# A change to a kernel

A Trainium2 kernel in raw Bass. Each change is traced through the code before it is run; then its result is given, and at the end why.

## The inputs

From the reference program:

~~~python
D_MODEL = 1024
BATCH = 1
SEQ = 512
DEPTH = 2
NORM_EPS = 1e-6
ROPE_BASE = 10000.0
RW_HEADS = 4
RW_HEAD_DIM = 64
RW_DIM = RW_HEADS * RW_HEAD_DIM
RW_DECAY_RANK = 32
RW_A_RANK = 32
RW_V_RANK = 32
RW_GATE_RANK = 64
RW_GN_EPS = 64e-5
RW_IN = 3 * RW_DIM + RW_DECAY_RANK + RW_A_RANK + RW_GATE_RANK
RET_HEADS = 4
RET_HEAD_DIM = 64
RET_DIM = RET_HEADS * RET_HEAD_DIM
RET_CHUNK = 128
RET_IN = 4 * RET_DIM
MLA_HEADS = 8
MLA_NOPE = 64
MLA_ROPE = 32
MLA_V = 64
MLA_Q_RANK = 384
MLA_KV_RANK = 256
MLA_DIM = MLA_HEADS * MLA_V
MLA_IN = MLA_Q_RANK + MLA_KV_RANK + MLA_ROPE
ATTN_BLOCK = 128
IN_DIM = RW_IN + RET_IN + MLA_IN
MIX_DIM = RW_DIM + RET_DIM + MLA_DIM
D_FF = -(-(8 * D_MODEL) // (3 * 256)) * 256
N_EVEN = (DEPTH + 1) // 2
N_ODD = DEPTH // 2
RG_WIDTH = D_MODEL
RG_HEADS = 8
RG_HEAD_DIM = RG_WIDTH // RG_HEADS
RG_CONV = 4
RG_C = 8.0
RG_CONV_LEFT = 2
SC_WIDTH = D_MODEL
SC_CONV = 3
SC_CONV_LEFT = 1
EVEN_IN = 2 * RG_WIDTH + 4 * SC_WIDTH
GLA_HEADS = 4
def setup_inputs(seed=0):
    out = dict(first_inputs(seed))
    for name, value in second_inputs(seed + 1).items():
        if name != "x":
            out[name + "_2"] = value
    return out
def setup_inputs(seed=0):
    import zlib
    import numpy as np
    out = dict(_drawn_inputs(seed))
    spreads = {}
    factors = {'rw_gn_b': 3.125,
     'rw_v0': 28.192,
     'mla_q_norm': 3.71,
     'rg_gate_b_2': 8.0,
     'rw_v1': 6.404,
     'rw_v2': 6.641}
    for name, (base, spread) in spreads.items():
        noise = np.random.default_rng([zlib.crc32(name.encode()), seed]).standard_normal(out[name].shape)
        drawn = base * np.exp(spread * noise) if base else spread * noise
        out[name] = jnp.asarray(drawn.astype(out[name].dtype))
    for name, factor in factors.items():
        out[name] = (out[name] * factor).astype(out[name].dtype)
    return out
~~~

## The kernel

This version passes the check below. Parts that the changes do not touch are left out, as marked.

~~~python
from contextlib import ExitStack
import numpy as np
import concourse.bass as bass
from concourse import mybir
ALU = mybir.AluOpType
ACT = mybir.ActivationFunctionType
F32 = mybir.dt.float32
F32R = mybir.dt.float32r
I32 = mybir.dt.int32
AX_X = mybir.AxisListType.X
P = 128
D = 1024
T = 512
NT = T // P
# ... lines 15 to 26 left out
MLA_H, MLA_NOPE, MLA_ROPE, MLA_V = 8, 64, 32, 64
MLA_QK = MLA_NOPE + MLA_ROPE
QT, KVT = 3, 2
Q_RANK, KV_RANK = QT * P, KVT * P
MLA_SCALE = MLA_QK ** -0.5
# ... lines 32 to 37 left out
SLOTS = 2
SLOT = 2048
# ... lines 40 to 262 left out
        self.sem, self.value = None, 0
    def up(self, sem):
        self.given[id(sem)] = self.given.get(id(sem), 0) + 1
        self.sem, self.value = sem, self.given[id(sem)]
        return sem
    def next(self, sem, n=1):
        self.seen[id(sem)] = self.seen.get(id(sem), 0) + n
        return self.seen[id(sem)]
def two_blocks(nc, x_in, pos_in, slabs_in, par_in, small_in, gates_in, con_in, out):
    with ExitStack() as ctx:
        def sb(name, shape, dt=F32):
            return ctx.enter_context(nc.sbuf_tensor(name, shape, dt))
        def sem(name):
            return ctx.enter_context(nc.semaphore(name))
# ... lines 277 to 282 left out
        ring_high_plain = nc.alloc_sbuf_tensor_at("ring_high_plain", [P, SLOTS, SLOT], F32, offset=high_at)
        ring_low_plain = nc.alloc_sbuf_tensor_at("ring_low_plain", [P, SLOTS, SLOT], F32, offset=low_at)
# ... lines 285 to 295 left out
        stat = sb("stat", [P, 4, MLA_H * NT])
# ... lines 297 to 303 left out
        def A(t, n=1):
            return arena[:, t:t + n, :]
# ... lines 306 to 309 left out
        def cst(name):
            o, n = CON[name]
            return con[:, o:o + n]
# ... lines 313 to 323 left out
        slab_loaded = [sem(f"slab_loaded{i}") for i in range(SLOTS)]
        psum_ready, act_released, dve_released = sem("psum_ready"), sem("act_released"), sem("dve_released")
        act_done, dve_done, pool_done = sem("act_done"), sem("dve_done"), sem("pool_done")
        released = {"act": act_released, "dve": dve_released}
# ... lines 328 to 344 left out
        shifted_ready = sem("shifted_ready")
        lora_ready = sem("lora_ready")
        latent_squares_ready = sem("latent_squares_ready")
        latent_ready = sem("latent_ready")
        krope_ready = sem("krope_ready")
# ... lines 350 to 355 stand in the diff
        decay_summed = sem("decay_summed")
        decays_ready = sem("decays_ready")
        scan_inputs_ready = sem("scan_inputs_ready")
        values_ready = sem("values_ready")
        r_decayed, k_decayed, k_carried = sem("r_decayed"), sem("k_decayed"), sem("k_carried")
# ... lines 361 to 390 left out
        split_index = {name: n for n, name in enumerate(split_slabs)}
# ... lines 392 to 405 left out
        def ring_tile(side, n):
            return side[:, n // 4, n % 4 * T:(n % 4 + 1) * T]
        def gla_t(hd, d, i):
            n = 3 * d + i
            return ring_tile(ring_high_plain, n) if hd % 3 == 2 else A((25, 47)[hd % 3] + n)[:, 0, :]
        def gv(j):
            return flat(8 + 2 * j, 2)
        def gla_state(hd, d, n):
            o = (d * 7 + n - 1) * 256
            if hd % 2:
                return flat(35, 7)[:, o:o + 256]
            return ring_low_plain[:, o // SLOT, o % SLOT:o % SLOT + 256]
# ... lines 418 to 429 stand in the diff
            return banks[book[key][0] % BANKS]
        def taken(key):
            _, who, count = book[key]
            return released[who], count
        block = ctx.enter_context(nc.Block())
        @block.tensor
        def _(pe):
            cnt = Count()
            def group(key, owner):
                n = len(order)
                if n >= BANKS:
                    _, who, count = book[order[n - BANKS]]
                    pe.wait_ge(released[who], count)
                owned[owner].append(key)
                book[key] = (n, owner, len(owned[owner]))
                order.append(key)
                return banks[n % BANKS]
            def split_slab(name):
                slab_group[slab_index[name]] = len(order)
                n = split_index[name]
                pe.wait_ge(slab_split, n + 1)
                return ring_high[:, n % SLOTS, :], ring_low[:, n % SLOTS, :]
# ... lines 452 to 455 left out
            def split_gemm(key, owner, weights, rights, step=None):
                b = group(key, owner)
# ... lines 458 to 468 left out
            def gemm(key, owner, out_rows, weights, rights, step=None, N=T):
                b = group(key, owner)
                for k, (w, r) in enumerate(zip(weights, rights)):
                    if step:
                        step(k)
                    mm = pe.matmul(b[out_rows, 0:N], w, r, start=(k == 0), stop=(k == len(weights) - 1))
                mm.then_inc(psum_ready, 1)
# ... lines 476 to 478 left out
            rows = slice(0, P)
# ... lines 480 to 489 left out
            def token_major(out, name, j, start, stop):
                high, low = split_slab(name)
                js = slice(j * P, (j + 1) * P)
# ... lines 493 to 515 left out
            def retention_rope(l):
                for i in range(4):
                    pe.wait_ge(*taken(("rqk", l, i)))
                    gemm(("rrot", l, i), "dve", rows, [cst("rot_ret")], [A(17 + i)[:, 0, :]])
            def low_rank(l, n, r):
                w = small[:, LORA + l * RW_DIM:LORA + (l + 1) * RW_DIM]
                for hp in range(2):
                    gemm(("z", l, n, hp), "act", rows, [w[r, hp * P:(hp + 1) * P]], [A(16)[r, 0, :]])
            def decay_and_rate(l):
                pe.wait_ge(lora_ready, cnt.next(lora_ready))
                low_rank(l, 0, slice(0, 32))
                low_rank(l, 1, slice(32, 64))
            def mla(l):
                q96, k96 = A(0, 8), A(31, 8)
# ... lines 530 to 533 left out
                for m in range(MLA_H // 2):
                    split_gemm(("q", l, m), "act", split_tiles(split_slab(f"q_nope{l}"), m * QT * P, QT), q_lat)
                for g in range(2):
                    pe.wait_ge(*taken(("qr", l, g)))
                    gemm(("qrot", l, g), "dve", rows, [cst("rot_mla")], [A(43 + g)[:, 0, :]])
                for m in range(MLA_H // 2):
                    split_gemm(("kn", l, m), "act", split_tiles(split_slab(f"kv_up{l}"), m * KVT * P, KVT), kv_lat,
                               parts_step if m == 0 else None)
                for j in range(NT):
                    v = split_slab(f"kv_up{l}")
                    b = group(("vt", l, j), "act")
                    for k in range(KVT):
                        ks = slice(MLA_H // 2 * KVT * P + k * T, MLA_H // 2 * KVT * P + (k + 1) * T)
                        mm = product(b[:, :], tuple(x[:, j * P:(j + 1) * P] for x in kv_lat[k]), (v[0][:, ks], v[1][:, ks]),
                                     k == 0, k == KVT - 1)
                    mm.then_inc(psum_ready, 1)
# ... lines 550 to 584 stand in the diff
                         [A(14 + k)[:, 0, :] for k in range(2)])
# ... lines 586 to 597 stand in the diff
                        gemm(("vgate", l, hp), "act", rows, [small[0:32, V2 + hp * P:V2 + (hp + 1) * P]],
                             [A(2)[0:32, 0, :]])
            def retention(l):
                for hp in range(2):
                    if hp == 0:
                        pe.wait_ge(ret_rope_ready, cnt.next(ret_rope_ready))
                    for j in range(NT):
                        for e in range(2):
                            r = slice(64 * e, 64 * e + 64)
                            gemm(("rs", l, 2 * hp + e, j), "dve", rows, [A(19 + hp)[r, 0, j * P:(j + 1) * P]],
                                 [A(17 + hp)[r, 0, j * P:T]], N=T - j * P)
                for hp in range(2):
                    b = group(("ry", l, hp), "act")
# ... lines 611 to 622 left out
                for hp in range(2):
                    pe.wait_ge(*taken(("ry", l, hp)))
                    gemm(("rss", l, hp), "act", rows, [cst("ones64")], [A(41 + hp)[:, 0, :]])
            def rwkv(l):
                pe.wait_ge(bonus_product_ready, cnt.next(bonus_product_ready))
                for hp in range(2):
                    gemm(("bonus", l, hp), "dve", rows, [cst("ones64")], [A(37 + hp)[:, 0, :]])
# ... lines 630 to 833 left out
                            split_gemm(("up", l, 0), "dve", split_tiles(both, DT * P, DT), fn_parts, parts_step)
# ... lines 835 to 919 left out
            def gla_scores(hd):
                pe.wait_ge(gla_inputs_ready, cnt.next(gla_inputs_ready))
                for d in range(2):
                    b = group(("gs", hd, d), "dve")
                    for j in range(NT):
                        js = slice(j * P, (j + 1) * P)
                        mm = pe.matmul(b[:, js], gla_t(hd, d, 2)[:, js], gla_t(hd, d, 1)[:, js], start=(j == 0), stop=(j == NT - 1))
                    mm.then_inc(psum_ready, 1)
                for d in range(2):
                    b = group(("gkt", hd, d), "act")
                    for j in range(NT):
                        js = slice(j * P, (j + 1) * P)
# ... lines 932 to 948 left out
            def gla_outputs(hd):
# ... lines 950 to 952 left out
                for eh in range(2):
                    b = group(("go", hd, eh), "act")
                    for j in range(NT):
                        js = slice(j * P, (j + 1) * P)
# ... lines 957 to 998 left out
        def _(act):
            cnt = Count()
            f = act.activation
            def copy_out(key, dst, rows=slice(0, P), n=T, scale=1.0, func=ACT.Copy):
                act.wait_ge(psum_ready, finished(key))
                b = bank(key)
                f(dst, b[rows, 0:n], func, scale=scale).then_inc(cnt.up(act_released), 1)
            def deviation(key, to, n, eps=0):
                act.wait_ge(psum_ready, finished(key))
                b = bank(key)
                f(to, b[:, :], ACT.Sqrt, bias=epsilon[:, eps:eps + 1],
                  scale=1.0 / n).then_inc(cnt.up(act_released), 1)
            splits = []
            def prepare(name, slabs=SLOTS):
                for n in range(len(splits), min(split_index[name] + slabs, len(split_slabs))):
                    slab, cols = plan[slab_index[split_slabs[n]]]
                    at = slab_index[slab]
                    act.wait_ge(slab_loaded[at % SLOTS], 16 * (at // SLOTS + 1))
                    if n >= SLOTS:
                        act.wait_ge(psum_ready, slab_group[slab_index[split_slabs[n - SLOTS]]] + 1)
                    f(ring_high[:, n % SLOTS, 0:cols], ring[:, at % SLOTS, 0:cols],
                      ACT.Copy).then_inc(cnt.up(slab_high_ready), 1)
                    splits.append(slab)
            def high(dst, src):
                f(R(dst), src, ACT.Copy).then_inc(cnt.up(high_ready), 1)
            def square_and_high(m, gain, dst):
# ... lines 1025 to 1027 left out
                f(R(dst), h[:, m, :], ACT.Copy, scale=gain).then_inc(cnt.up(high_ready), 1)
            def scaled_silu(key, dst):
                act.wait_ge(scaled_ready, cnt.next(scaled_ready))
                f(dst, bank(key)[:, :], ACT.Silu).then_inc(cnt.up(act_released), 1)
            act.wait_ge(epsilon_ready, cnt.next(epsilon_ready, 4))
            for l in range(DEPTH):
                if l == 0:
                    act.wait_ge(par_loaded, 16)
                    for m in range(DT):
                        act.wait_ge(x_loaded[m // 2], 16)
                        f(R(HN_HIGHS[m]), h[:, m, :], ACT.Copy, scale=pr(f"attn_norm{l}", m)).then_inc(cnt.up(high_ready), 1)
# ... lines 1039 to 1041 left out
                if l == 0:
                    for n in range(2):
# ... lines 1044 to 1046 left out
                        f(trig[:, 2 * n, :], trig[:, 2 * n, :], ACT.Sin, scale=0.5).then_inc(cnt.up(act_done), 1)
# ... lines 1048 to 1074 left out
                for n in range(2):
                    act.wait_ge(psum_ready, finished(("rv", l, n)))
                    b = bank(("rv", l, n))
                    for i in range(2):
                        ins = f(A(21 + n)[:, 0, i * 256:(i + 1) * 256], b[:, i * 256:(i + 1) * 256], ACT.Copy,
                                scale=rstd_token[:, 2 * n + i:2 * n + i + 1])
                        ins.then_inc(cnt.up(act_released if i else act_done), 1)
# ... lines 1082 to 1086 left out
                def both_heads(key, first, scale=1.0):
                    act.wait_ge(psum_ready, finished(key))
                    b = bank(key)
                    for n in range(2):
                        ins = f(A(first + n)[0:64, 0, :], b[64 * n:64 * n + 64, :], ACT.Copy, scale=scale)
                        ins.then_inc(cnt.up(act_released if n else act_done), 1)
                for g in range(2):
# ... lines 1094 to 1102 stand in the diff
                    copy_out(("vt", l, j), A(39 + j)[:, 0, :])
                act.wait_ge(krope_spread, cnt.next(krope_spread))
                for n, (dst, bias) in enumerate(((25, "w0"), (29, "a0"))):
                    for hp in range(2):
                        act.wait_ge(psum_ready, finished(("z", l, n, hp)))
# ... lines 1108 to 1126 stand in the diff
                act.wait_ge(decay_summed, cnt.next(decay_summed))
                f(A(33, 2), A(25, 2), ACT.Exp, scale=-HALF_E).then_inc(cnt.up(decays_ready), 1)
                f(A(35, 2), A(27, 2), ACT.Exp, scale=HALF_E).then_inc(cnt.up(decays_ready), 1)
                f(decay_end[:, :, :], A(27, 2).rearrange("p a (c t) -> p a c t", t=RW_CHUNK)[:, :, :, RW_CHUNK - 1],
                         ACT.Exp, scale=-HALF_E).then_inc(cnt.up(decays_ready), 1)
                act.wait_ge(cnt.sem, cnt.value)
                f(A(27, 2), A(27, 2), ACT.Exp, scale=-HALF_E).then_inc(cnt.up(decays_ready), 1)
                if l:
# ... lines 1135 to 1142 stand in the diff
                        b = bank(("vgate", l, hp))
                        f(A(hp)[:, 0, :], b[:, :], ACT.Sigmoid, bias=pr(f"v0{l}", hp)).then_inc(cnt.up(act_released), 1)
                for hp in range(2):
                    act.wait_ge(psum_ready, finished(("ry", l, hp)))
                    b = bank(("ry", l, hp))
                    f(A(39 + hp)[:, 0, :], b[:, :], ACT.Copy).then_inc(cnt.up(act_done), 1)
                    f(A(41 + hp)[:, 0, :], b[:, :], ACT.Square).then_inc(cnt.up(act_released), 1)
# ... lines 1150 to 1153 left out
                for n in range(4):
                    for hp in range(2):
# ... lines 1156 to 1158 left out
                        f(dst[:, :, hp * P:(hp + 1) * P], b[:, :].rearrange("p (j d) -> p j d", d=P),
                                     ACT.Copy).then_inc(cnt.up(act_released), 1)
                for e in range(2):
                    copy_out(("L", l, e), A(17 + e)[:, 0, :])
                act.wait_ge(mix_ret_ready, cnt.next(mix_ret_ready))
                for i in range(2):
                    copy_out(("z", l, 2, i), A(39 + i)[:, 0, :])
                for n in range(len(LEVELS)):
                    for e in range(2):
                        copy_out(("T1", l, n, e), A(49 + e)[:, 0, :])
                    if n < 2:
                        copy_out(("MV", l, n), A(35 + n)[:, 0, :])
                for hp in range(2):
                    for name, to in (("W", 25), ("U", 31)):
# ... lines 1173 to 1175 left out
                        f(dst[:, :, hp * P:(hp + 1) * P], b[:, :].rearrange("p (j d) -> p j d", d=P), ACT.Copy).then_inc(cnt.up(act_released), 1)
# ... lines 1177 to 1182 left out
                for s in range(2):
# ... lines 1184 to 1186 left out
                    f(dst[:, :, s, :], b[:, :].rearrange("p (j t) -> p j t", t=RW_CHUNK), ACT.Copy).then_inc(cnt.up(act_released), 1)
# ... lines 1188 to 1206 left out
                for half in range(2):
                    for j in range(half * FH, (half + 1) * FH):
                        prepare(f"gu{l}_{j}")
                        if l == 0 and j == 2:
                            act.wait_ge(lam_exp_ready, cnt.next(lam_exp_ready))
                            f(sp_t[:, 0, :], sp_t[:, 0, :], ACT.Exp, scale=-1.0).then_inc(cnt.up(lam_ready), 1)
# ... lines 1213 to 1222 left out
                for m in range(DT):
                    prepare(f"down{l}_{m}_1")
                    act.wait_ge(*taken(("down", l, m, 1)))
                    if l == DEPTH - 1:
                        if m >= 2:
                            act.wait_ge(gained_used, cnt.next(gained_used))
                        f(A(8 + m % 2)[:, 0, :], h[:, m, :], ACT.Square, scale=pr("final_norm", m)).then_inc(cnt.up(act_done), 1)
# ... lines 1230 to 1236 left out
            def recurrence(m):
                for d in range(2):
                    for g in range(2):
# ... lines 1240 to 1243 left out
                        f(A(26 + 2 * d + g)[:, 0, :], b[:, :], ACT.Sigmoid,
                                     bias=pr("gate_b", (d * 2 + g) * DT + m)).then_inc(cnt.up(act_released), 1)
                act.wait_ge(cnt.sem, cnt.value)
                for d in range(2):
                    r = A(26 + 2 * d)[:, 0, :]
                    f(A(48 + d)[:, 0, :], r, ACT.Tanh, scale=splus[:, d * DT + m:d * DT + m + 1]).then_inc(cnt.up(act_done), 1)
                    f(rg_a(d), r, ACT.Exp, scale=sp_t[:, 1, d * DT + m:d * DT + m + 1]).then_inc(cnt.up(act_done), 1)
# ... lines 1251 to 1285 left out
            for m in range(DT):
                act.wait_ge(residual_ready, cnt.next(residual_ready))
                f(R(HN_HIGHS[m]), h[:, m, :], ACT.Copy, scale=pr("odd_pre", m)).then_inc(cnt.up(high_ready), 1)
# ... lines 1289 to 1293 left out
            def gla_logs(hd):
                for d in range(2):
                    act.wait_ge(gla_min_ready, cnt.next(gla_min_ready))
                    z = gla_t(hd, d, 1)
                    f(z, z, ACT.Exp, scale=-1.0).then_inc(cnt.up(act_done), 1)
                    act.wait_ge(cnt.sem, cnt.value)
                    f(z, z, ACT.Ln, bias=1.0).then_inc(cnt.up(gla_log_ready), 1)
# ... lines 1301 to 1309 left out
            for n in range(4):
# ... lines 1311 to 1317 left out
                for jj in range(2):
# ... lines 1319 to 1321 left out
                    for i in range(2):
                        ins = f(dst[:, i, n * 256:(n + 1) * 256], b[:, i * 256:(i + 1) * 256], ACT.Copy,
                                scale=rstd_token[:, 2 * jj + i:2 * jj + i + 1])
# ... lines 1325 to 1369 left out
        def _(dve):
            cnt = Count()
            tt, stt, ts, cp = dve.tensor_tensor, dve.scalar_tensor_tensor, dve.tensor_scalar, dve.tensor_copy
            MUL, ADD, SUB, MAX, MIN = ALU.mult, ALU.add, ALU.subtract, ALU.max, ALU.min
# ... lines 1374 to 1460 left out
            def recurrence_rates():
# ... lines 1462 to 1471 left out
                dve.reciprocal(splus[:, :], splus[:, :]).then_inc(cnt.up(dve_done), 1)
# ... lines 1473 to 1492 left out
            for l in range(DEPTH):
# ... lines 1494 to 1500 left out
                if l == 0:
# ... lines 1502 to 1509 left out
                    cp(posf, A(0)[:, 0, :].bitcast(I32)).then_inc(cnt.up(dve_done), 1)
                    dve.wait_ge(cnt.sem, cnt.value)
                    for n in range(2):
# ... lines 1513 to 1518 left out
                        ts(turns, turns, MAGIC, None, SUB).then_inc(cnt.up(dve_done), 1)
# ... lines 1520 to 1530 left out
                cp(stat[:, 0, 0:1], stat[:, 1, 0:1]).then_inc(cnt.up(rstd_token_ready), 1)
# ... lines 1532 to 1545 left out
                cp(stat[:, 0, 0:1], stat[:, 1, 0:1]).then_inc(cnt.up(shifted_ready), 1)
# ... lines 1547 to 1555 left out
                cp(stat[:, 0, 0:1], stat[:, 1, 0:1]).then_inc(cnt.up(krope_scaled), 1)
# ... lines 1557 to 1561 left out
                kr, tmp = A(30)[64:96, 0, :], A(5)[64:96, 0, :]
                tt(tmp, b[64:96, :], sin_m[64:96], MUL).then_inc(cnt.up(dve_released), 1)
                tt(kr, kr, cos_m[64:96], MUL).then_inc(cnt.up(dve_done), 1)
                dve.wait_ge(cnt.sem, cnt.value)
                tt(kr, kr, tmp, ADD).then_inc(cnt.up(krope_ready), 1)
# ... lines 1567 to 1585 left out
                for i in range(4):
                    dve.wait_ge(psum_ready, finished(("rrot", l, i)))
                    b = bank(("rrot", l, i))
                    x, tmp = A(17 + i)[:, 0, :], A(4 + i)[:, 0, :]
                    tt(tmp, b[:, :], sin_r, MUL).then_inc(cnt.up(dve_released), 1)
                    tt(x, x, cos_r, MUL).then_inc(cnt.up(dve_done), 1)
                    dve.wait_ge(cnt.sem, cnt.value)
                    tt(x, x, tmp, ADD).then_inc(cnt.up(ret_rope_ready if i == 3 else dve_done), 1)
                dve.wait_ge(cnt.sem, cnt.value)
                prepare(f"q_rope{l}")
                prepare(f"q_nope{l}")
                for g in range(2):
                    dve.wait_ge(psum_ready, finished(("qrot", l, g)))
                    b = bank(("qrot", l, g))
                    q, tmp = A(43 + g)[:, 0, :], A(45 + g)[:, 0, :]
                    tt(tmp, b[:, :], sin_m, MUL).then_inc(cnt.up(dve_released), 1)
                    tt(q, q, cos_m, MUL).then_inc(cnt.up(dve_done), 1)
# ... lines 1603 to 1640 stand in the diff
                    for hp in range(2):
                        dve.wait_ge(*taken(("kks", l, hp)))
                        ts(A(31 + hp)[:, 0, :], A(31 + hp)[:, 0, :], 1e-12, None, MAX).then_inc(cnt.up(dve_done), 1)
                    dve.wait_ge(cnt.sem, cnt.value)
                    for hp in range(2):
                        invert(("kks", l, hp), 31 + hp)
# ... lines 1647 to 1657 left out
                def decayed():
# ... lines 1659 to 1666 left out
                    for hp in range(2):
                        end = decay_end[:, hp, :, None].broadcast_to((P, NC, RW_CHUNK))
# ... lines 1669 to 1671 left out
                for hp in range(2):
                    off = 0
                    for j in range(NT):
                        n = T - j * P
                        for hd in (2 * hp, 2 * hp + 1):
# ... lines 1677 to 1679 left out
                            tt(dst, b[:, 0:n], con[:, o + hd * T:o + hd * T + n], MUL).then_inc(cnt.up(dve_released), 1)
# ... lines 1681 to 1693 left out
                for hp in range(2):
                    dve.wait_ge(psum_ready, finished(("bonus", l, hp)))
                    b = bank(("bonus", l, hp))
                    tt(A(37 + hp)[:, 0, :], b[:, :], v_(hp), MUL).then_inc(cnt.up(dve_released), 1)
# ... lines 1698 to 1703 left out
                for e in range(2):
                    dve.wait_ge(psum_ready, finished(("N", l, 1)))
                    b = bank(("N", l, e))
                    tt(eight(Xt[:, e, :]), eight(b[:, :]), own("own_upper_pair"), MUL).then_inc(cnt.up(dve_released), 1)
# ... lines 1708 to 1713 left out
                for e in range(2):
                    dve.wait_ge(psum_ready, finished(("M", l, 1)))
                    b = bank(("M", l, e))
                    tt(eight(A(51 + e)[:, 0, :]), eight(b[:, :]), own("own_upper_strict"), MUL).then_inc(cnt.up(dve_released), 1)
                for n in range(len(LEVELS)):
                    for e in range(2):
                        for which, M in (("Xt", Xt), ("X", X))[:1 if n == len(LEVELS) - 1 else 2]:
# ... lines 1721 to 1724 left out
                            tt(M[:, e, :], M[:, e, :], b[:, :], ADD).then_inc(cnt.up(dve_released), 1)
                state = flat(14, 3)
                dve.wait_ge(end_diagonal_ready, cnt.next(end_diagonal_ready))
                for n in range(2):
                    dve.wait_ge(psum_ready, finished(("G", l, 1)))
                    width = (NC - 1 + 1 - n) // 2 * P
                    tt(A(49 + n)[:, 0, 0:width], bank(("G", l, n))[:, 0:width], A(51 + n)[:, 0, 0:width],
                       ADD).then_inc(cnt.up(dve_released), 1)
                dve.wait_ge(cnt.sem, cnt.value)
                cp(stat[:, 0, 0:1], stat[:, 1, 0:1]).then_inc(cnt.up(transition_ready), 1)
                def own_scores(name, to):
                    for e in range(2):
                        dve.wait_ge(psum_ready, finished((name, l, 1)))
                        b = bank((name, l, e))
                        tt(eight(A(to + e)[:, 0, :]), eight(b[:, :]), own("own_upper"), MUL).then_inc(cnt.up(dve_released), 1)
                def read_keys():
                    r = A(10, 2).rearrange("p h (j s t) -> p (h j) s t", s=2, t=RW_CHUNK)
                    for s in range(2):
                        dve.wait_ge(psum_ready, finished(("read", l, 1)))
                        tt(r[:, :, s, :], r[:, :, s, :], eight(bank(("read", l, s))[:, :]), ADD).then_inc(cnt.up(dve_released), 1)
# ... lines 1745 to 1747 left out
                cp(state[:, P:2 * P], A(27)[:, 0, 0:P]).then_inc(cnt.up(state_ready), 1)
                own_scores("RB", 17)
                for c in range(1, NC - 1):
                    dve.wait_ge(psum_ready, finished(("st", l, c)))
                    new = state[:, (c + 1) * P:(c + 2) * P]
                    tt(new, bank(("st", l, c))[:, 0:P], A(27 + c % 2)[:, 0, c // 2 * P:(c // 2 + 1) * P],
                       ADD).then_inc(cnt.up(dve_released), 1)
                    dve.wait_ge(cnt.sem, cnt.value)
                    cp(stat[:, 0, 0:1], stat[:, 1, 0:1]).then_inc(cnt.up(state_ready), 1)
# ... lines 1757 to 1760 left out
                for hp in range(2):
# ... lines 1762 to 1764 left out
                    stt(y, b[:, :], -1.0 / RW_HD, y, MUL, ADD).then_inc(cnt.up(dve_released), 1)
# ... lines 1766 to 1781 left out
                for half in range(2):
                    for j in range(half * FH, (half + 1) * FH):
# ... lines 1784 to 1794 left out
                        tt(a, A(j % 2)[:, 0, :], b[:, :], MUL).then_inc(cnt.up(dve_released), 1)
# ... lines 1796 to 1902 left out
            cp(stat[:, 0, 0:1], stat[:, 1, 0:1]).then_inc(cnt.up(rstd_token_ready), 1)
            for m in range(8):
                dve.wait_ge(psum_ready, finished(("qk", m)))
                stt(A(m)[:, 0, :], bank(("qk", m))[:, :], P ** -0.5 if m < 4 else 1.0, rstd[:, :], MUL,
                    MUL).then_inc(cnt.up(dve_released), 1)
# ... lines 1908 to 1911 left out
            def gla_inputs(hd):
                for d in range(2):
# ... lines 1914 to 1917 left out
                    ts(z, b[:, :], pr("b_gate", d * GLA_H + hd), 0.0, ADD, MAX).then_inc(cnt.up(dve_released), 1)
                    dve.wait_ge(cnt.sem, cnt.value)
                    tt(z, z, g, SUB).then_inc(cnt.up(gla_min_ready), 1)
            def gla_cum(hd):
                for d in range(2):
                    dve.wait_ge(gla_log_ready, cnt.next(gla_log_ready))
                    g, z, cum = gla_t(hd, d, 0), gla_t(hd, d, 1), gla_t(hd, d, 2)
                    tt(cum, g, z, SUB).then_inc(cnt.up(dve_done), 1)
                    dve.wait_ge(cnt.sem, cnt.value)
                    step = slice(None) if d == 0 else slice(None, None, -1)
                    dve.tensor_tensor_scan(g[:, step], cst("carry"), cum[:, step], 0.0, MUL, ADD).then_inc(cnt.up(gla_cum_ready), 1)
# ... lines 1929 to 1941 left out
            def gla_states(hd):
# ... lines 1943 to 1949 left out
                tt(f4(pt), f4(b[:, :]), bc4("upper"), MUL).then_inc(cnt.up(dve_released), 1)
                dve.wait_ge(psum_ready, finished(("gs", hd, 1)))
                b = bank(("gs", hd, 1))
                tt(f4(backward), f4(b[:, :]), bc4("lower"), MUL).then_inc(cnt.up(dve_released), 1)
                dve.wait_ge(cnt.sem, cnt.value)
                tt(pt, pt, backward, ADD).then_inc(cnt.up(gla_pt_ready), 1)
                for parts in (GLA_PARTS[0:2], GLA_PARTS[2:4]):
# ... lines 1957 to 1963 left out
                    for step in sorted({step for steps in parts for step in steps}):
                        dve.wait_ge(cnt.sem, cnt.value)
                        for d in range(2):
# ... lines 1967 to 1973 left out
                            if last:
                                ins.then_inc(cnt.up(dve_released), 1)
# ... lines 1976 to 1978 left out
            def gla_gated(hd):
# ... lines 1980 to 1988 left out
                cp(stat[:, 0, 0:1], stat[:, 1, 0:1]).then_inc(cnt.up(gla_o_used), 1)
# ... lines 1990 to 2025 left out
        def _(pool):
            cnt = Count()
            total, sq = A(51)[:, 0, :], A(50)[:, 0, :]
            for m in range(DT):
                pool.wait_ge(x_loaded[m // 2], 16)
                if m:
                    pool.wait_ge(cnt.sem, cnt.value)
                    pool.tensor_tensor(sq, h[:, m, :], h[:, m, :], ALU.mult).then_inc(cnt.up(pool_done), 1)
                    pool.wait_ge(cnt.sem, cnt.value)
                    pool.tensor_tensor(total, total, sq, ALU.add).then_inc(
                        cnt.up(squares_summed if m == DT - 1 else pool_done), 1)
                else:
                    pool.tensor_tensor(total, h[:, m, :], h[:, m, :], ALU.mult).then_inc(cnt.up(pool_done), 1)
            pool.wait_ge(con_loaded, 16)
            for l in range(DEPTH):
                pool.wait_ge(krope_ready, cnt.next(krope_ready))
# ... lines 2042 to 2047 stand in the diff
                if l:
                    pool.tensor_tensor(first, first, v, ALU.subtract).then_inc(cnt.up(pool_done), 1)
                    pool.wait_ge(*taken(("vgate", l, 1)))
                    pool.wait_ge(cnt.sem, cnt.value)
                    pool.tensor_tensor(first, first, gate, ALU.mult).then_inc(cnt.up(pool_done), 1)
                    pool.wait_ge(cnt.sem, cnt.value)
                    pool.tensor_tensor(v, v, first, ALU.add).then_inc(cnt.up(values_ready), 1)
                else:
                    pool.tensor_copy(first, v).then_inc(cnt.up(values_ready), 1)
# ... lines 2057 to 2059 left out
                pool.tensor_tensor(A(12, 2), A(12, 2), A(35, 2), ALU.mult).then_inc(cnt.up(k_decayed), 1)
# ... lines 2061 to 2063 left out
                end = decay_end[:, :, :].rearrange("p a c -> p (a c)")[:, :, None].broadcast_to((P, 2 * NC, RW_CHUNK))
                pool.tensor_tensor(chunked(27), chunked(12), end, ALU.mult).then_inc(cnt.up(k_carried), 1)
                pool.wait_ge(cnt.sem, cnt.value)
                for n, b in enumerate(LEVELS):
                    mask = cst(f"lower_off{b}")[:, None, :].broadcast_to((P, NC, RW_CHUNK))
                    for e in range(2):
# ... lines 2070 to 2073 left out
                        pool.tensor_tensor(A(19 + e)[:, 0, :].rearrange("p (j t) -> p j t", t=RW_CHUNK),
                                           A(17 + e)[:, 0, :].rearrange("p (j t) -> p j t", t=RW_CHUNK), mask,
                                           ALU.mult).then_inc(cnt.up(lower_off_ready), 1)
                pool.wait_ge(psum_ready, finished(("MV", l, 1)))
                for n in range(2):
                    diagonal = A(51 + n)[:, 0, :].rearrange("p (j a d) -> p j a d", a=2, d=RW_HD)
                    eye = cst("ident_heads")[:, None, None, :].broadcast_to((P, NT, 2, RW_HD))
                    ends = decay_end[:, :, n::2].rearrange("p a j -> p j a")[:, :, :, None].broadcast_to((P, NT, 2, RW_HD))
                    pool.tensor_tensor(diagonal, eye, ends, ALU.mult).then_inc(cnt.up(end_diagonal_ready if n else pool_done), 1)
# ... lines 2083 to 2092 left out
        def _(sp):
# ... lines 2094 to 2097 left out
            for n, (name, cols) in enumerate(plan):
                if n >= SLOTS:
                    before = plan[n - SLOTS][0]
                    sp.wait_ge(slab_split, split_index[before] + 1)
                src = slabs_in[at:at + P * cols].rearrange("(p n) -> p n", p=P)
                sp.dma_start(ring[:, n % SLOTS, 0:cols], src).then_inc(slab_loaded[n % SLOTS], 16)
# ... lines 2104 to 2142 left out
~~~

## The check

Each version is built for the chip and then run in the instruction-level simulator with its race detector on. The run must end, and the outputs must be finite and agree with the reference within bounds. A version can fail by a data race, a semaphore race, a deadlock, NaN or inf, wrong values, a read of memory that it has not written, or a refusal by the build. The simulator fills memory that was never written with NaN and refuses most reads of bytes that still belong to an earlier tile.

## Change 1, to the kernel above

~~~diff
--- before.py
+++ after.py
@@ -350,6 +350,8 @@
         krope_spread = sem("krope_spread")
         qrope_ready = sem("qrope_ready")
         bias_ready = sem("bias_ready")
+        row_factor_ready = sem("row_factor_ready")
+        rows_scaled = sem("rows_scaled")
         ret_rope_ready = sem("ret_rope_ready")
         mix_ret_ready = sem("mix_ret_ready")
         kk_square_ready = sem("kk_square_ready")
@@ -418,12 +420,16 @@
         GLA_KT, GLA_PT, GLA_O, GLA_SQ, GLA_DEV = 31, 33, 42, 44, 46
         def gla_mix(m):
             return m // 2 + 4 * (m % 2)
-        T_OWNER = ("act", "dve", "act", "dve")
-        def probabilities(hd, i):
-            first, second = (hd - 1, 30 + hd) if hd else (51, 52)
-            if i == NT - 1:
-                return A(50 + hd % 3)[:, 0, :]
-            return A(second)[:, 0, 0:3 * P] if i == 2 else A(first)[:, 0, i * P:(2 * i + 1) * P]
+        T_OWNER = ("act", "dve", "dve", "act")
+        P_TILES = 6
+        def q_tile(hd):
+            return (hd + MLA_H // 2) % MLA_H
+        def probabilities(u):
+            return A(47 + u % P_TILES)[:, 0, 0:(u % NT + 1) * P]
+        def turned(l, hd):
+            side = (ring_high_plain, ring_low_plain)[hd % 2]
+            slot = (split_index[f"q_nope{l}"] + hd // 2) % SLOTS
+            return side[:, slot, :].rearrange("p (j t) -> p j t", t=T)
         def finished(key):
             return book[key][0] + 1
         def bank(key):
@@ -550,35 +556,34 @@
                 decay_and_rate(l)
                 pe.wait_ge(krope_spread, cnt.next(krope_spread))
                 units = [(hd, i) for hd in range(MLA_H) for i in range(NT)]
-                for u in range(len(units) + 3):
+                for u in range(len(units) + 6):
                     if u < len(units):
                         hd, i = units[u]
                         if i == 0:
                             pe.wait_ge(*taken(("kn", l, hd // 2)))
                             pe.wait_ge(qrope_ready, cnt.next(qrope_ready))
-                        gemm(("s", l, u), "act", rows, [q96[0:MLA_QK, hd, i * P:(i + 1) * P]],
+                        gemm(("s", l, u), "act", rows, [q96[0:MLA_QK, q_tile(hd), i * P:(i + 1) * P]],
                              [k96[0:MLA_QK, hd, 0:(i + 1) * P]], N=(i + 1) * P)
-                    if 0 <= u - 2 < len(units):
-                        w = u - 2
-                        pe.wait_ge(*taken(("s", l, w)))
+                    if 0 <= u - 4 < len(units):
+                        w = u - 4
+                        pe.wait_ge(rows_scaled, cnt.next(rows_scaled))
                         b = group(("t", l, w), T_OWNER[w % NT])
                         for j in range(units[w][1] + 1):
-                            mm = pe.transpose(b[:, j * P:(j + 1) * P], A(47 + w % 3)[:, 0, j * P:(j + 1) * P],
-                                              cst("ident"))
+                            js = slice(j * P, (j + 1) * P)
+                            mm = pe.transpose(b[:, js], probabilities(w)[:, js], cst("ident"))
                         mm.then_inc(psum_ready, 1)
-                    if 0 <= u - 3 < len(units) and (u - 3) % NT == NT - 1:
-                        hd = (u - 3) // NT
-                        for w in range(hd * NT, (hd + 1) * NT):
+                    if u >= 6 and (u - 6) % 8 == 7:
+                        pair_of = (u - 6) // 8
+                        for w in range(8 * pair_of, 8 * pair_of + 8):
                             pe.wait_ge(*taken(("t", l, w)))
-                        if hd == 0:
+                        if pair_of == 0:
                             pe.wait_ge(*taken(("vt", l, NT - 1)))
-                        b = group(("pv", l, hd), "dve")
-                        for i in range(NT):
-                            p = probabilities(hd, i)
-                            for j in range(i + 1):
-                                mm = pe.matmul(b[:, i * 64:(i + 1) * 64], p[:, j * P:(j + 1) * P],
-                                               A(39 + j)[:, 0, hd * 64:(hd + 1) * 64], start=(i == 0 and j == 0),
-                                               stop=(i == NT - 1 and j == i))
+                        b = group(("pv", l, pair_of), "act")
+                        for j in range(NT):
+                            for e in range(2):
+                                hd = 2 * pair_of + e
+                                mm = pe.matmul(b[64 * e:64 * e + 64, j * P:T], A(39 + j)[:, 0, hd * 64:(hd + 1) * 64],
+                                               turned(l, hd)[:, j, j * P:T], start=(j == 0), stop=(j == NT - 1))
                         mm.then_inc(psum_ready, 1)
                 if l:
                     gemm(("vlow", l), "act", slice(0, 32), [small[:, V1 + 32 * k:V1 + 32 * (k + 1)] for k in range(2)],
@@ -586,12 +591,6 @@
                 pe.wait_ge(kk_square_ready, cnt.next(kk_square_ready))
                 for hp in range(2):
                     gemm(("kks", l, hp), "act", rows, [cst("ones64")], [A(hp)[:, 0, :]])
-                pe.wait_ge(*taken(("pv", l, MLA_H - 1)))
-                for m in range(4):
-                    b = group(("ot", l, m), "act")
-                    for i in range(NT):
-                        mm = pe.transpose(b[:, i * P:(i + 1) * P], A(43 + i)[:, 0, m * P:(m + 1) * P], cst("ident"))
-                    mm.then_inc(psum_ready, 1)
                 if l:
                     pe.wait_ge(*taken(("vlow", l)))
                     for hp in range(2):
@@ -1094,9 +1093,9 @@
                     copy_out(("qr", l, g), A(43 + g)[:, 0, :], scale=-MLA_SCALE)
                 prepare(f"q_nope{l}")
                 for m in range(MLA_H // 2):
-                    if m == 2:
+                    if m == 0:
                         act.wait_ge(ret_rope_ready, cnt.next(ret_rope_ready))
-                    both_heads(("q", l, m), 2 * m, -MLA_SCALE)
+                    both_heads(("q", l, m), q_tile(2 * m), -MLA_SCALE)
                 for m in range(MLA_H // 2):
                     both_heads(("kn", l, m), 31 + 2 * m)
                 for j in range(NT):
@@ -1108,19 +1107,23 @@
                         b = bank(("z", l, n, hp))
                         f(A(dst + hp)[:, 0, :], b[:, :], ACT.Sigmoid, bias=pr(f"{bias}{l}", hp)).then_inc(cnt.up(act_released), 1)
                 act.wait_ge(praw_used, cnt.next(praw_used, 3))
-                for u in range(MLA_H * NT + 2):
+                for u in range(MLA_H * NT + 7):
+                    w = u - 5
+                    if 0 <= w < MLA_H * NT and T_OWNER[w % NT] == "act":
+                        act.wait_ge(psum_ready, finished(("t", l, w)))
+                        i = w % NT
+                        f(turned(l, w // NT)[:, 0:i + 1, i * P:(i + 1) * P],
+                          bank(("t", l, w))[:, 0:(i + 1) * P].rearrange("p (j t) -> p j t", t=P),
+                          ACT.Copy).then_inc(cnt.up(act_released), 1)
+                    if u >= 7 and (u - 7) % 8 == 7:
+                        copy_out(("pv", l, (u - 7) // 8), A(4 + (u - 7) // 8)[:, 0, :])
                     if u < MLA_H * NT:
                         act.wait_ge(psum_ready, finished(("s", l, u)))
-                        b = bank(("s", l, u))
-                        n = (u % NT + 1) * P
                         act.wait_ge(bias_ready, cnt.next(bias_ready))
-                        if u >= 3:
-                            act.wait_ge(psum_ready, finished(("t", l, u - 3)))
-                        f(A(47 + u % 3)[:, 0, 0:n], b[:, 0:n], ACT.Exp, bias=stat[:, 1, u:u + 1],
-                                     scale=-1.0, accum_out=stat[:, 2, u:u + 1]).then_inc(cnt.up(act_released), 1)
-                    w = u - 2
-                    if w >= 0 and T_OWNER[w % NT] == "act":
-                        copy_out(("t", l, w), probabilities(w // NT, w % NT), n=(w % NT + 1) * P)
+                        if u >= P_TILES:
+                            act.wait_ge(psum_ready, finished(("t", l, u - P_TILES)))
+                        f(probabilities(u), bank(("s", l, u))[:, 0:(u % NT + 1) * P], ACT.Exp, bias=stat[:, 1, u:u + 1],
+                          scale=-1.0, accum_out=stat[:, 2, u:u + 1]).then_inc(cnt.up(act_released), 1)
                 for hp in range(2):
                     ins = f(A(hp)[:, 0, :], A(12 + hp)[:, 0, :], ACT.Square, scale=pr(f"k_k{l}", hp))
                     ins.then_inc(cnt.up(kk_square_ready if hp else act_done), 1)
@@ -1135,8 +1138,6 @@
                     copy_out(("vlow", l), A(2)[0:32, 0, :], rows=slice(0, 32))
                 for hp in range(2):
                     deviation(("kks", l, hp), A(31 + hp)[:, 0, :], 1, 2)
-                for m in range(4):
-                    copy_out(("ot", l, m), A(4 + m)[:, 0, :])
                 if l:
                     for hp in range(2):
                         act.wait_ge(psum_ready, finished(("vgate", l, hp)))
@@ -1603,38 +1604,31 @@
                     dve.wait_ge(cnt.sem, cnt.value)
                     for i in range(4):
                         r = slice(32 * i, 32 * i + 32)
-                        tt(A(4 * g + i)[64:96, 0, :], q[r], tmp[r], ADD).then_inc(cnt.up(qrope_ready), 1)
-                dve.wait_ge(cnt.sem, cnt.value)
-                for hp in range(2):
-                    dve.wait_ge(*taken(("z", l, 0, hp)))
-                    dve.tensor_tensor_scan(A(27 + hp)[:, 0, :], cst("carry"), A(25 + hp)[:, 0, :], 0.0, MUL, ADD).then_inc(cnt.up(dve_done), 1)
-                dve.wait_ge(cnt.sem, cnt.value)
-                tt(A(25, 2), A(27, 2), A(25, 2), SUB).then_inc(cnt.up(decay_summed), 1)
-                for u in range(MLA_H * NT + 3):
+                        tt(A(q_tile(4 * g + i))[64:96, 0, :], q[r], tmp[r], ADD).then_inc(cnt.up(qrope_ready), 1)
+                dve.wait_ge(cnt.sem, cnt.value)
+                for u in range(MLA_H * NT + 5):
                     if u < MLA_H * NT:
                         n = (u % NT + 1) * P
                         dve.wait_ge(psum_ready, finished(("s", l, u)))
                         b = bank(("s", l, u))
                         dve.tensor_tensor_reduce(b[:, 0:n], b[:, 0:n], cst("causal")[:, T - n:T], 1.0, -NEG, ADD, MIN,
                                                  accum_out=stat[:, 1, u:u + 1]).then_inc(cnt.up(bias_ready), 1)
-                    w = u - 2
+                    w = u - 1
                     if 0 <= w < MLA_H * NT:
-                        hd, i = w // NT, w % NT
-                        n = (i + 1) * P
-                        if T_OWNER[i] == "dve":
-                            dve.wait_ge(psum_ready, finished(("t", l, w)))
-                            cp(probabilities(hd, i), bank(("t", l, w))[:, 0:n]).then_inc(cnt.up(dve_released), 1)
-                        if i == NT - 1:
-                            dve.reciprocal(stat[:, 3, w - i:w + 1], stat[:, 2, w - i:w + 1]).then_inc(cnt.up(dve_done), 1)
-                    w = u - 3
-                    if w >= 0 and w % NT == NT - 1:
-                        hd = w // NT
+                        dve.wait_ge(*taken(("s", l, w)))
+                        dve.reciprocal(stat[:, 3, w:w + 1], stat[:, 2, w:w + 1]).then_inc(cnt.up(row_factor_ready), 1)
+                    w = u - 5
+                    if 0 <= w < MLA_H * NT and T_OWNER[w % NT] == "dve":
+                        i = w % NT
+                        dve.wait_ge(psum_ready, finished(("t", l, w)))
+                        cp(turned(l, w // NT)[:, 0:i + 1, i * P:(i + 1) * P],
+                           bank(("t", l, w))[:, 0:(i + 1) * P].rearrange("p (j t) -> p j t", t=P)).then_inc(cnt.up(dve_released), 1)
+                    if u == 2 * NT:
+                        for hp in range(2):
+                            dve.wait_ge(*taken(("z", l, 0, hp)))
+                            dve.tensor_tensor_scan(A(27 + hp)[:, 0, :], cst("carry"), A(25 + hp)[:, 0, :], 0.0, MUL, ADD).then_inc(cnt.up(dve_done), 1)
                         dve.wait_ge(cnt.sem, cnt.value)
-                        dve.wait_ge(psum_ready, finished(("pv", l, hd)))
-                        b = bank(("pv", l, hd))
-                        tt(A(43, 4)[:, :, hd * 64:(hd + 1) * 64], b[:, 0:NT * 64].rearrange("p (i d) -> p i d", d=64),
-                           stat[:, 3, w - NT + 1:w + 1][:, :, None].broadcast_to((P, NT, 64)),
-                           MUL).then_inc(cnt.up(dve_released), 1)
+                        tt(A(25, 2), A(27, 2), A(25, 2), SUB).then_inc(cnt.up(decay_summed), 1)
                 r_, k_, v_ = (lambda hp: A(10 + hp)[:, 0, :]), (lambda hp: A(12 + hp)[:, 0, :]), (
                     lambda hp: A(14 + hp)[:, 0, :])
                 def removal_key():
@@ -2042,6 +2036,10 @@
                 pool.wait_ge(psum_ready, finished(("rv", l, 1)))
                 src = A(30)[64:96]
                 pool.tensor_copy(A(31, 8)[64:96], src.broadcast_to((32, 8, T))).then_inc(cnt.up(krope_spread), 1)
+                for u in range(MLA_H * NT):
+                    pool.wait_ge(row_factor_ready, cnt.next(row_factor_ready))
+                    pool.tensor_scalar(probabilities(u), probabilities(u), stat[:, 3, u:u + 1], None,
+                                       ALU.mult).then_inc(cnt.up(rows_scaled), 1)
                 pool.wait_ge(cnt.sem, cnt.value)
                 v, first, gate = A(14, 2), A(8, 2), A(0, 2)
                 pool.wait_ge(shifted_ready, cnt.next(shifted_ready))
~~~

### Trace

1. Hunks in order.
 - Two semaphores are added: `row_factor_ready` and `rows_scaled`.
 - `T_OWNER` becomes act, dve, dve, act. Probabilities move to six tiles, A(47)..A(52). `q_tile` rotates the q heads by 4. `turned` places transposed probabilities in the plain ring aliases.
 - PE: `t` lags `s` by 4 trips and waits on `rows_scaled`. `pv` becomes one group per head pair, owned by act. The `ot` transposes are removed.
 - ACT: the `ret_rope_ready` wait moves to m == 0. The loop now evacuates `t` and `pv`, then does the Exp. The `ot` copies are removed.
 - DVE: qrope destinations are rotated, a reciprocal is done per unit, and the decay scan moves to u == 8.
 - Pool: 32 in-place row scalings per layer.

2. q placement. `q_tile(hd)` gives heads 0..3 → tiles 4..7 and heads 4..7 → tiles 0..3. ACT writes `q_tile(2 * m)` = 4, 6, 0, 2 plus n; DVE writes `q_tile(4 * g + i)` at rows 64:96; PE reads `q_tile(hd)`. All three agree. Tiles 4..7 held the retention-rope `tmp`, which DVE reads up to the ADD of i == 3. That ADD increments `ret_rope_ready`, and the earlier ADDs are covered by the `dve_done` wait before it. ACT now waits for it at m == 0, before its first write to tile 4. Could this wait hang? DVE handles `rrot` before `prepare(f"q_rope{l}")`, which also splits the `q_nope` slab, and PE needs that split before it can issue `q`, so `rrot` cannot depend on ACT's `q` copies.

3. Release order. `taken` counts groups per owner in PE issue order, so ACT must release in that same order. PE: s0 s1 s2 s3 s4 t0 s5 s6 s7 t3 s8 t4 (t1, t2 belong to dve). ACT: trips 0..4 release s0..s4, trip 5 t0 then s5, trips 6 and 7 s6 and s7, trip 8 t3 then s8, trip 9 t4. These match. Pair 0: PE trip 13 issues s13, t9 (dve), pv0; ACT trip 14 skips t9, copies pv0, then does s14. Last trips: PE t31 at 35 and pv3 at 37; ACT t31 at 36 and pv3 at 38, inside its 39 trips. DVE releases w = 1, 2, 5, 6, ..., 30, also in order, and its 37 trips reach w = 31.

4. Can the four engines wait on each other?
 - PE trip u needs `rows_scaled` for u-4. That needs the reciprocal of u-4, in DVE trip u-3, after the reduction of s(u-3). s(u-3) is already issued.
 - The reciprocal needs ACT's Exp of u-4. ACT trip u-4 wants t(u-9), and for tile reuse t(u-10), both issued by then.
 - With eight banks, s(u) reuses the bank of s(u-4), released in ACT trip u-4. t(u-4) reuses that of t(u-8), released in trip u-3 of ACT or DVE.
 - A `pv` in the window moves the reused group to t(u-8), s(u-3) or that `pv` itself, all still reachable with what is issued.
 - pv0 at trip 13 waits t0..t7; t7 leaves in ACT trip 12 and t6 in DVE trip 11.
 The value of `BANKS` is left out; with the memory's eight banks no cycle appears.

5. Probability tiles. Writer: Exp of u into A(47 + u % 6), accumulating into `stat[:, 2, u]`. DVE waits `taken(("s", l, w))` and writes `stat[:, 3, w]`; Pool waits `row_factor_ready` and scales in place; PE waits `rows_scaled` and transposes. Reuse at u = 6 waits `psum_ready` of t0, the last reader. Is A(50) at u = 3 touched too early? Exp 3 follows `psum_ready` of s3 (PE past `krope_spread` from Pool), `bias_ready` from DVE and ACT's own `praw_used`, so all earlier engine work is behind these waits as far as the printed lines show. Pool takes an fp32 `[P, 1]` scalar and only SBUF, so rule 3 of the Trainium skill's PSUM page is kept.

6. Ring space. `turned` uses `[P, 4, 512]` = 2048 columns, exactly SLOT. Pair 0 takes the `q_nope` slot, pair 1 the other, pair 2 the first again. First write: w = 0 after t0, which PE issues after the `vt` groups, the last readers of `kv_up`. Matmuls complete in program order by the Trainium skill's TensorE page, so those reads are done. For pair 2, w = 16 waits t16, issued at PE trip 20, after pv0 at trip 13. The side alternates by head and both writers wait the same kind of count. Can the next slab's split land there? `prepare(f"q_nope{l}")` stops at index + 2, and no later `prepare` stands on ACT before the loop's end. By then ACT has waited for pv3. The low half on DVE needs the high half first to subtract it; that body is left out.

7. Read coverage and values. Writes fill blocks j = 0..i at columns of i, and `pv` reads `[:, j, j*P:T]`, that is i >= j, all written. `pv` output rows 64e..64e+63 are separate quadrant pairs. The Trainium skill's PSUM page has the start clear only the bank × written quadrants, so e = 1's start leaves e = 0's sum alone. j = 0 covers all 512 columns, and later blocks add to their suffixes. V of block j is A(39 + j). The result has rows of heads 2m, 2m+1 by token, just what `ot` m placed in A(4 + m). Dividing rows before the product equals dividing afterwards.

8. Destination A(4 + pair) holds heads 0..3 of q. pv0 follows s13, and head 0 ended at s3; pv1 follows s21, and heads 1..3 ended at s15. The rotation exists for this and holds. After the loop `A(hp)` squares overwrite heads 4 and 5, past s31.

9. Decay scan at u == 8 waits `z`, which ACT releases before its loop, and `decay_summed` is consumed after ACT's loop. ACT's trips before that need nothing from it. Pool's following `wait_ge(cnt.sem, cnt.value)` now waits for `rows_scaled`, its own final count. Pool's values work starts later; nothing in the loop waits on it. With `ot` gone from PE and ACT alike, the order `kks`, then `vgate` stays equal on both. Any reader naming `ot` in left-out lines cannot be judged.

10. The riskiest new access is the write of `turned` for pair 2 over pair 0's slot. It is closed by `wait_ge(psum_ready, finished(("t", l, w)))`, since t16 and later follow pv0 on PE. No fault stands; the forecast is a pass.

Verdict before the run: it passes the check (chance of passing: 84 in 100).

### Result

The version passed the check. It also gave the right result on a Trainium2 chip.

## Why change 1 passed

A near version failed with a data race:

~~~text
PsumBankConflict: PSUM bank conflict (core 0): PE WRITE(bank7) and the earlier Activation READ(bank7) both use PSUM bank 7, partitions 0-31, and nothing orders them: the earlier instruction is Activation instruction #82 and engine PE is only synchronized with Activation instructions through #81.
Prior Instruction I-11927 : ACT Activation wait:S[psum_ready]>=56 out=[dt.float32@ring_high_plain_49_set:[[4096, 128], [1, 128]]] in=[dt.float32@bank7_set:[[512, 128], [1, 128]], 0, 1, 0] func=ActivationFunctionType.Copy  update:S[act_released]++1
[cut]
~~~

From that version to this one:

~~~diff
--- before.py
+++ after.py
@@ -1109,11 +1109,4 @@
                 act.wait_ge(praw_used, cnt.next(praw_used, 3))
                 for u in range(MLA_H * NT + 7):
-                    if u < MLA_H * NT:
-                        act.wait_ge(psum_ready, finished(("s", l, u)))
-                        act.wait_ge(bias_ready, cnt.next(bias_ready))
-                        if u >= P_TILES:
-                            act.wait_ge(psum_ready, finished(("t", l, u - P_TILES)))
-                        f(probabilities(u), bank(("s", l, u))[:, 0:(u % NT + 1) * P], ACT.Exp, bias=stat[:, 1, u:u + 1],
-                          scale=-1.0, accum_out=stat[:, 2, u:u + 1]).then_inc(cnt.up(act_released), 1)
                     w = u - 5
                     if 0 <= w < MLA_H * NT and T_OWNER[w % NT] == "act":
@@ -1125,4 +1118,11 @@
                     if u >= 7 and (u - 7) % 8 == 7:
                         copy_out(("pv", l, (u - 7) // 8), A(4 + (u - 7) // 8)[:, 0, :])
+                    if u < MLA_H * NT:
+                        act.wait_ge(psum_ready, finished(("s", l, u)))
+                        act.wait_ge(bias_ready, cnt.next(bias_ready))
+                        if u >= P_TILES:
+                            act.wait_ge(psum_ready, finished(("t", l, u - P_TILES)))
+                        f(probabilities(u), bank(("s", l, u))[:, 0:(u % NT + 1) * P], ACT.Exp, bias=stat[:, 1, u:u + 1],
+                          scale=-1.0, accum_out=stat[:, 2, u:u + 1]).then_inc(cnt.up(act_released), 1)
                 for hp in range(2):
                     ins = f(A(hp)[:, 0, :], A(12 + hp)[:, 0, :], ACT.Square, scale=pr(f"k_k{l}", hp))
~~~

The weak place is release order. `group` gives each bank user a running count per owner, and `taken` assumes the owner's nth release belongs to its nth group. That rule comes from the code. PE issues t0 in trip 4, before s5, so t0 is the sixth ACT group of the loop and s5 the seventh. ACT copies t(u-5) and then `pv` before the Exp of s(u), so `cnt.up(act_released)` rises in PE's order.

The near version placed the Exp first. In trip 5 the Exp of s5 then gave the sixth release and the copy of t0 the seventh. PE, waiting for t0's count, could reuse its bank while the copy still read it. The message fits: the prior instruction waits `psum_ready]>=56`, so it is group 55, bank 55 mod 8 = 7. It copies 128 columns to `ring_high_plain`, a `turned` write of an even head's first block. PE is synchronized only through #81, one short of #82. The message does not give the group name; an ACT-owned t with i = 0 is the likely one.

The moved lines also put Exp s14 before pv0, which PE issues before s14; the message does not show that swap failing.

The trace in hindsight. Step 3 decided it: it matched ACT's releases to PE's group order through trips 0 to 9, pair 0 and the last trips, which is exactly what the near version breaks. Step 10 named the `turned` slot reuse as riskiest, while the near run points to the release order already closed in step 3. Step 4 assumed eight banks; the message's bank7 at count 56 agrees, and the pass shows no deadlock. Steps 5, 6 and 9 rested partly on left-out lines: earlier users of the tiles, the DVE low-half split, and any other reader of `ot`. The passes settle those doubts for this version's run.

To carry over. When a change reorders evacuations on an engine whose releases are counted on one semaphore, list the producer's group order per owner and the releaser's order trip by trip; a swap lets a wait be met by the wrong release.
